# A change to a kernel

A Trainium2 kernel in Tile for eight cores. Each change is traced through the code before it is run; then its result is given, and at the end why.

## The inputs

From the reference program:

~~~python
D_MODEL = 2048
BATCH = 1
SEQ = 256
DEPTH = 2
ROPE_THETA = 10000.0
LN_EPS = 1e-5
RET_HEADS = 4
RET_HEAD_DIM = 256
RET_WIDTH = RET_HEADS * RET_HEAD_DIM
RET_CHUNK = 128
CONV_CHANNELS = D_MODEL - RET_WIDTH
CONV_TAPS = 31
EVEN_IN = 4 * RET_WIDTH + 2 * CONV_CHANNELS
DSA_HEADS = 16
DSA_HEAD_DIM = D_MODEL // DSA_HEADS
DSA_KV_HEADS = 4
IDX_HEADS = 16
IDX_DIM = 64
TOPK_MAX = 256
QUERY_BLOCK = 128
ODD_IN = DSA_HEADS * DSA_HEAD_DIM + 2 * DSA_KV_HEADS * DSA_HEAD_DIM + IDX_HEADS * IDX_DIM + IDX_DIM + IDX_HEADS
N_EXPERTS = 16
N_GROUPS = 4
EXPERTS_PER_GROUP = N_EXPERTS // N_GROUPS
TOP_K = 2
EXPERT_FF = 512
N_EVEN = (DEPTH + 1) // 2
N_ODD = DEPTH // 2
DEEPNORM_ALPHA = (2 * DEPTH) ** 0.25
DEEPNORM_BETA = (8 * DEPTH) ** -0.25
kernel_name = 'hybrid_retention_conformer_dsa_moe'
f32 = jnp.float32
_drawn_inputs = setup_float32
def setup_float32(seed: int = 0) -> dict:
    key = jax.random.key(0)
    ks = jax.random.split(key, 18)
    def nrm(k, shape, scale):
        return jax.random.normal(k, shape, f32) * scale
    return {
        'x': nrm(ks[0], (BATCH, SEQ, D_MODEL), 1.0),
        'even_w_in': nrm(ks[1], (N_EVEN, D_MODEL, EVEN_IN), D_MODEL ** -0.5),
        'even_ret_gn_g': 1.0 + nrm(ks[2], (N_EVEN, RET_WIDTH), 0.02),
        'even_conv_w': nrm(ks[3], (N_EVEN, CONV_TAPS, CONV_CHANNELS), CONV_TAPS ** -0.5),
        'even_conv_b': nrm(ks[4], (N_EVEN, CONV_CHANNELS), 0.02),
        'even_conv_ln_g': 1.0 + nrm(ks[5], (N_EVEN, CONV_CHANNELS), 0.02),
        'even_conv_ln_b': nrm(ks[6], (N_EVEN, CONV_CHANNELS), 0.02),
        'even_w_out': nrm(ks[7], (N_EVEN, D_MODEL, D_MODEL), D_MODEL ** -0.5 * DEEPNORM_BETA),
        'odd_w_in': nrm(ks[8], (N_ODD, D_MODEL, ODD_IN), D_MODEL ** -0.5),
        'odd_w_out': nrm(ks[9], (N_ODD, DSA_HEADS * DSA_HEAD_DIM, D_MODEL), (DSA_HEADS * DSA_HEAD_DIM) ** -0.5 * DEEPNORM_BETA),
        'mix_ln_g': 1.0 + nrm(ks[10], (DEPTH, D_MODEL), 0.02),
        'mix_ln_b': nrm(ks[11], (DEPTH, D_MODEL), 0.02),
        'moe_w_gu': nrm(ks[12], (DEPTH, N_EXPERTS, D_MODEL, 2 * EXPERT_FF), D_MODEL ** -0.5),
        'moe_w_down': nrm(ks[13], (DEPTH, N_EXPERTS, EXPERT_FF, D_MODEL), EXPERT_FF ** -0.5 * DEEPNORM_BETA),
        'ffn_ln_g': 1.0 + nrm(ks[14], (DEPTH, D_MODEL), 0.02),
        'ffn_ln_b': nrm(ks[15], (DEPTH, D_MODEL), 0.02),
        'router_w': nrm(ks[16], (D_MODEL, N_EXPERTS), D_MODEL ** -0.5),
        'router_b': nrm(ks[17], (N_EXPERTS,), 0.01),
    }
def setup_float32(seed=0):
    import zlib
    import numpy as np
    out = dict(_drawn_inputs(seed))
    spreads = {}
    factors = {'even_ret_gn_g': 4.18,
     'even_conv_ln_b': 2.804,
     'even_conv_b': 3.498,
     'even_conv_ln_g': 3.01}
    for name, (base, spread) in spreads.items():
        noise = np.random.default_rng([zlib.crc32(name.encode()), seed]).standard_normal(out[name].shape)
        drawn = base * np.exp(spread * noise) if base else spread * noise
        out[name] = __import__('jax').numpy.asarray(drawn.astype(out[name].dtype))
    for name, factor in factors.items():
        out[name] = (out[name] * factor).astype(out[name].dtype)
    return out
def setup_inputs():
    return {k: jnp.asarray(v).astype(jnp.bfloat16) for k, v in setup_float32(0).items()}
~~~

## The kernel

This version passes the check below.

~~~python
import numpy as np
import ml_dtypes
import concourse.bass as bass
from concourse import mybir
BF = mybir.dt.bfloat16
F32 = mybir.dt.float32
F16 = mybir.dt.float16
ALU = mybir.AluOpType
ACT = mybir.ActivationFunctionType
AX = mybir.AxisListType
ALPHA = 4.0 ** 0.25
EPS = 1e-5
GROUPS = [list(range(8))]
NEG = -1e30
def input_shard_spec():
    return {
        "moe_w_gu": (None, ("core_a", "core_b", "hbm"), None, None),
        "moe_w_down": (None, ("core_a", "core_b", "hbm"), None, None),
        "odd_w_out": (None, ("core_a", "core_b", "hbm"), None),
    }
def _tables():
    t = {}
    f32 = np.float32
    bf = ml_dtypes.bfloat16
    sel = np.zeros((128, 2, 32), f32)
    for R in range(8):
        for p in range(16):
            for b in range(2):
                sel[R * 16 + p, b, b * 16 + p] = 1.0
    i = np.arange(128)
    def rot(n):
        m = np.zeros((n, n), f32)
        for d in range(n // 2):
            m[d + n // 2, d] = -1.0
            m[d, d + n // 2] = 1.0
        return m
    z64 = np.zeros((64, 64), f32)
    rot64 = np.block([[rot(64), z64], [z64, rot(64)]])
    dup = np.concatenate([np.eye(64, dtype=f32)] * 2, 1)
    rotdup = np.concatenate([rot(64)] * 2, 1)
    pad = np.zeros((64, 128), f32)
    selj = np.zeros((128, 128), f32)
    for j in range(4):
        selj[j] = (i // 16) % 4 == j
    t["id"] = np.eye(128).astype(bf)
    t["tb"] = np.concatenate([np.triu(np.ones((128, 128)), 1), sel.reshape(128, 64), rot64,
                              np.concatenate([dup, pad]), np.concatenate([rotdup, pad]), rot(128), selj], 1).astype(bf)
    pos = np.arange(256).astype(f32)
    def cs(half):
        inv = (10000.0 ** (-np.arange(half, dtype=np.float64) / half)).astype(f32)
        ang = pos[:, None] * inv[None, :]
        return np.cos(ang.astype(np.float64)).T.astype(f32), np.sin(ang.astype(np.float64)).T.astype(f32)
    t["rope"] = np.concatenate(cs(128), 1).astype(f32)
    t["rope64"] = np.concatenate([np.tile(m, (2, 1)) for m in cs(64)], 1).astype(f32)
    t["rope32"] = np.concatenate([np.tile(m, (4, 1)) for m in cs(32)], 1).astype(f32)
    blk = ((i[:, None] % 16 == i[None, :] % 16) & (i[:, None] // 64 == i[None, :] // 64)) / 2048.0
    t["tf"] = np.concatenate([blk, np.tile(np.arange(64)[None] - 1000.0, (128, 1))], 1).astype(f32)
    dec = np.zeros((8, 128, 2, 256), f32)
    q = np.arange(256)
    for r in range(8):
        lg = np.log(1.0 - 2.0 ** (-5.0 - (r // 2)))
        for kt in range(2):
            k = kt * 128 + np.arange(128)
            d = q[None, :] - k[:, None]
            dec[r, :, kt, :] = np.where(d >= 0, np.exp(np.maximum(d, 0) * lg), 0.0)
    own = np.zeros((8, 128, 64), f32)
    selh = np.zeros((8, 128, 2), f32)
    cm = np.zeros((8, 32, 256), f32)
    for r in range(8):
        for p in range(16):
            for b in range(2):
                own[r, 16 * r + p, b * 32 + b * 16 + p] = 1.0
        for hh in range(2):
            selh[r, 64 + 2 * r + hh, hh] = 1.0
        for a in range(2):
            for p in range(16):
                T = a * 128 + r * 16 + p
                cm[r, a * 16 + p] = np.where(np.arange(256) <= T, 0.0, NEG)
    t["dec"] = np.concatenate([dec.reshape(8, 128, 512)[:, :, np.r_[0:256, 384:512]], selh], 2).astype(f32)
    t["own"] = own.astype(bf)
    t["cmask"] = cm
    return t
def kernel(tc, ins, outs):
    from contextlib import ExitStack
    with ExitStack() as es:
        es.enter_context(tc.manual_schedule())
        _body(tc, ins, outs, es)
def _body(tc, ins, outs, es):
    from contextlib import ExitStack
    nc = tc.nc
    x = ins["x"][0]
    out = outs[0]
    T = {k: nc.inline_tensor(v, name="tb_" + k) for k, v in _tables().items()}
    cp = es.enter_context(tc.sbuf_pool(name="const", bufs=1))
    wp = es.enter_context(tc.sbuf_pool(name="wts", bufs=13))
    ap_ = es.enter_context(tc.sbuf_pool(name="acts", bufs=1))
    sp = es.enter_context(tc.sbuf_pool(name="small", bufs=2))
    pp = es.enter_context(tc.psum_pool(name="ps", bufs=8))
    p0_open = ExitStack()
    p0 = p0_open.enter_context(tc.sbuf_pool(name="phase0", bufs=1))
    V, S, G, PE = nc.vector, nc.scalar, nc.gpsimd, nc.tensor
    def psum(shape, dt=F32):
        return pp.tile(shape, dt, name="ps", tag="ps")
    flip = [0]
    def evac(o, i):
        flip[0] ^= 1
        if flip[0]:
            V.tensor_copy(o, i)
        else:
            S.copy(o, i)
    def warm(n, rhs):
        ps = psum([128, 512])
        for i in range(n):
            PE.matmul(ps[:], lhsT=ident, rhs=rhs, start=True, stop=True)
    ld = nc.sync.dma_start
    gld = nc.gpsimd.dma_start
    xt = ap_.tile([128, 2, 2048], BF, name="xt", tag="htok")
    for i in range(2):
        for a in range(2):
            ld(out=xt[:, a, i * 1024:(i + 1) * 1024], in_=x[a * 128:(a + 1) * 128, i * 1024:(i + 1) * 1024])
    ident_t = cp.tile([128, 128], BF, name="ident")
    ld(out=ident_t[:], in_=T["id"][:])
    ident = ident_t[:]
    pid = nc.sync.partition_id()
    head = pid // 2
    pidv = nc.vector.partition_id()
    pidg = nc.gpsimd.partition_id()
    def rowb(nm, src, n=128):
        t = p0.tile([128, n], BF, name="rb_" + nm)
        gld(out=t[:], in_=src.broadcast_to([128, n]))
        return t
    cw = p0.tile([31, 128], BF, name="cw")
    gld(out=cw[:], in_=ins["even_conv_w"][0][:, bass.ds(pidg * 128, 128)])
    cb = p0.tile([1, 128], BF, name="cb")
    gld(out=cb[:], in_=ins["even_conv_b"][:, bass.ds(pidg * 128, 128)])
    cl_g = rowb("clg", ins["even_conv_ln_g"][:, bass.ds(pidg * 128, 128)])
    cl_b = rowb("clb", ins["even_conv_ln_b"][:, bass.ds(pidg * 128, 128)])
    gn_g = rowb("gng", ins["even_ret_gn_g"][:, bass.ds(pidg * 128, 128)])
    own = p0.tile([128, 64], BF, name="own")
    gld(out=own[:], in_=T["own"][:].rearrange("r p q -> p r q")[:, bass.ds(pidg, 1)].rearrange("p o q -> p (o q)"))
    stream = []
    def wld(out, in_):
        stream.append((out, in_))
    def pump(n=10 ** 6):
        for o_, i_ in stream[:n]:
            ld(out=o_, in_=i_)
        del stream[:n]
    def hold(ap):
        t = sp.tile([1, 4], ap.dtype, name="hold")
        ld(out=t[:], in_=ap)
    def wseg(src, offs, n, kk=0):
        t = wp.tile([128, 16, 256], BF, name="ring", tag="ring")
        kk = 512 // n
        for c, off in enumerate(offs):
            sl = slice(off, off + n) if isinstance(off, int) else bass.ds(off, n)
            for i in range(0, 16, kk):
                wld(out=t[:, i:i + kk, c * n:(c + 1) * n], in_=src[:, i:i + kk, sl])
        return t
    def wrows(srcs):
        t = wp.tile([128, 2, 2048], BF, name="ring", tag="ring")
        for i, sr in enumerate(srcs):
            for c in range(4):
                wld(out=t[:, i, c * 512:(c + 1) * 512], in_=sr[:, c * 512:(c + 1) * 512])
        return t
    ew = ins["even_w_in"][0].rearrange("(k p) c -> p k c", p=128)
    w_gab = wseg(ew, [pid * 128 + 4096, pid * 128 + 5120], 128)
    w_q = wseg(ew, [head * 256], 256)
    pump()
    rope0 = p0.tile([128, 512], F32, name="rope0")
    ld(out=rope0[:], in_=T["rope"][:])
    rcos, rsin = rope0[:, 0:256], rope0[:, 256:512]
    pump()
    tb = cp.tile([128, 832], BF, name="tb")
    ld(out=tb[:], in_=T["tb"][:])
    tri = tb[:, 0:128]
    sel = tb[:, 128:192].rearrange("p (b m) -> p b m", b=2)
    rot64, dup, rotdup, rot128, selj = (tb[:, o:o + 128] for o in (192, 320, 448, 576, 704))
    w_k = wseg(ew, [head * 256 + 1024], 256)
    pump()
    dec = p0.tile([128, 386], F32, name="dec")
    ld(out=dec[:], in_=T["dec"][:].rearrange("r p q -> p r q")[:, bass.ds(pid, 1)].rearrange("p o q -> p (o q)"))
    selh = cp.tile([128, 2], F32, name="selh")
    w_v = wseg(ew, [head * 256 + 2048], 256)
    w_g = wseg(ew, [pid * 128 + 3072], 128)
    wo = ins["even_w_out"][0]
    w_o0 = wrows([wo[bass.ds(pid * 128 + 1024, 128), :], wo[bass.ds(pid * 128, 128), :]])
    pump()
    tf = cp.tile([128, 192], F32, name="tf")
    ld(out=tf[:], in_=T["tf"][:])
    blk, iota = tf[:, 0:128], tf[:, 128:192]
    rw = cp.tile([128, 16, 16], BF, name="rw")
    ld(out=rw[:], in_=ins["router_w"].rearrange("(c p) e -> p c e", p=128))
    rb = cp.tile([32, 16], BF, name="rb")
    ld(out=rb[:], in_=ins["router_b"][:].unsqueeze(0).broadcast_to([32, 16]))
    def moe_weights(l):
        W = [[{}, []] for e in range(2)]
        for e in range(2):
            gu = ins["moe_w_gu"][l, e].rearrange("(k p) c -> p k c", p=128)
            for c in (0, 2, 1, 3):
                W[e][0][c] = wseg(gu, [c * 256], 256)
        for c in range(2):
            for e in range(2):
                dn = ins["moe_w_down"][l, e].rearrange("(k p) c -> p k c", p=128)
                W[e][1].append(wrows([dn[:, c * 2 + i, :] for i in range(2)]))
        return W
    W0 = moe_weights(0)
    PUMP = [46, 12, 60, 12]
    pump(PUMP.pop(0))
    ones = cp.tile([128, 128], BF, name="ones")
    G.memset(ones[:], 1.0)
    mhalf = cp.tile([128, 2], F32, name="mhalf")
    G.memset(mhalf[:], -0.5)
    u = ap_.tile([128, 286], F16, name="u")
    G.memset(u[:, 0:30], 0.0)
    ident16 = cp.tile([128, 128], F16, name="ident16")
    V.tensor_copy(ident16[:], ident)
    identf = cp.tile([128, 128], F32, name="identf")
    V.tensor_copy(identf[:], ident)
    alphaI = cp.tile([128, 128], F32, name="alphaI")
    V.tensor_scalar(alphaI[:], ident, ALPHA, None, ALU.mult)
    def rstd_of(var_ap, n, eps):
        P = var_ap.shape[0]
        r = sp.tile([128, 2], F32, name="rsr")
        src = var_ap
        if eps is not None:
            v = sp.tile([128, 2], F32, name="rsv")
            V.tensor_scalar(v[:P, :n], var_ap, eps, None, ALU.add)
            src = v[:P, :n]
        G.tensor_tensor(r[:P, :n], src, mhalf[:P, :n], ALU.pow)
        return r
    def silu2(o, h_ap, shape, other=None):
        n = int(np.prod(shape[1:]))
        t = sp.tile([128, 512], F32, name="sg", tag="s2")
        tv = t[:shape[0], :n]
        S.activation(tv, h_ap, ACT.Tanh, scale=0.5)
        if other is None:
            V.scalar_tensor_tensor(o, tv, 1.0, h_ap, ALU.add, ALU.mult)
        else:
            V.scalar_tensor_tensor(tv, tv, 1.0, h_ap, ALU.add, ALU.mult)
            V.scalar_tensor_tensor(o, tv, 0.5, other, ALU.mult, ALU.mult)
    xT = ap_.tile([128, 16, 256], BF, name="xT", tag="xT")
    for g4 in range(4):
        ps = psum([128, 4, 256], BF)
        for c in range(4):
            for a in range(2):
                PE.transpose(ps[:, c, a * 128:(a + 1) * 128], xt[:, a, (g4 * 4 + c) * 128:(g4 * 4 + c + 1) * 128], ident)
        evac(xT[:, g4 * 4:(g4 + 1) * 4, :], ps[:])
    cwf_ps = psum([128, 31], BF)
    PE.transpose(cwf_ps[:], cw[:], ident_t[:31, :31])
    cwT = p0.tile([128, 31], F32, name="cwT")
    V.tensor_copy(cwT[:], cwf_ps[:])
    diag = ap_.tile([128, 32, 128], BF, name="diag", tag="parth")
    for t in range(31):
        if t % 3:
            V.tensor_scalar(diag[:, t, :], ident, cwT[:, t:t + 1], None, ALU.mult)
        else:
            S.activation(diag[:, t, :], ident, ACT.Copy, scale=cwT[:, t:t + 1])
    def projT(w, c0):
        ps = psum([128, 256])
        for k in range(16):
            PE.matmul(ps[:], lhsT=w[:, k, c0:c0 + 128], rhs=xT[:, k, :], start=k == 0, stop=k == 15)
        return ps
    ps_gb = projT(w_gab, 128)
    ps_ga = projT(w_gab, 0)
    sg = sp.tile([128, 512], F32, name="sg", tag="s2")
    S.activation(sg[:, :256], ps_gb[:], ACT.Tanh, scale=0.5)
    V.tensor_scalar(sg[:, :256], sg[:, :256], 0.5, 0.5, ALU.mult, ALU.add)
    V.tensor_tensor(u[:, 30:286], sg[:, :256], ps_ga[:], ALU.mult)
    q1 = projT(w_q, 0)
    ps_cv = psum([128, 2, 128])
    cstat = p0.tile([128, 2, 6], F32, name="cstat")
    cy = p0.tile([128, 2, 128], F32, name="cy")
    for a in range(2):
        for t in range(31):
            PE.matmul(ps_cv[:, a, :], lhsT=u[:, a * 128 + t:a * 128 + t + 128], rhs=diag[:, t, :], start=t == 0, stop=False)
        PE.matmul(ps_cv[:, a, :], lhsT=ones[0:1, :], rhs=cb[:], start=False, stop=True)
    for a in range(2):
        V.bn_stats(cstat[:, a, :], ps_cv[:, a, :])
    S.copy(cy[:], ps_cv[:])
    cst_r = p0.tile([128, 8, 12], F32, name="cstr")
    with tc.collective(replica_groups=GROUPS, shared_outs=[cst_r[:]], sems=1) as cc:
        (s0,) = cc.sems
        inc = cc.remote_dma_broadcast_einops(cst_r[:], cstat[:].rearrange("p a s -> p (a s)"), remote_sem=s0, repeat="R p f -> S p R f")
        cc.wait_inc(s0, inc, acquire=[cst_r[:]])
    def rope_feat(ps1, ps2, nm):
        o = p0.tile([128, 2, 256], F16, name=nm)
        t = [sp.tile([128, 256], F32, name="rt", tag="s1", bufs=4) for _ in range(4)]
        V.tensor_tensor(t[0][:], ps1[:], rcos, ALU.mult)
        V.tensor_tensor(t[3][:], ps1[:], rsin, ALU.mult)
        V.tensor_tensor(t[1][:], ps2[:], rsin, ALU.mult)
        V.tensor_tensor(t[2][:], ps2[:], rcos, ALU.mult)
        V.tensor_tensor(o[:, 0, :], t[0][:], t[1][:], ALU.subtract)
        V.tensor_tensor(o[:, 1, :], t[2][:], t[3][:], ALU.add)
        return o
    q2 = projT(w_q, 128)
    qT = rope_feat(q1, q2, "qT")
    k1, k2 = projT(w_k, 0), projT(w_k, 128)
    kT = rope_feat(k1, k2, "kT")
    vs = p0.tile([128, 2, 256], F16, name="vs")
    for a in range(2):
        ps = psum([128, 256])
        for k in range(16):
            PE.matmul(ps[:], lhsT=xT[:, k, a * 128:(a + 1) * 128], rhs=w_v[:, k, :], start=k == 0, stop=k == 15)
        S.copy(vs[:, a, :], ps[:])
    mixT = p0.tile([128, 2, 256], F16, name="mixT")
    cmv = p0.tile([128, 2, 2], F32, name="cmv")
    cst_v = cst_r[:].rearrange("p r (a s) -> p a r s", a=2)
    cst_c = p0.tile([128, 2, 48], F32, name="cstc")
    for a in range(2):
        V.tensor_copy(cst_c[:, a].rearrange("p (r s) -> p r s", r=8), cst_v[:, a])
    for a in range(2):
        V.bn_aggr(cmv[:, a, :], cst_c[:, a])
    crs = rstd_of(cmv[:, :, 1], 2, EPS)
    gnh = p0.tile([128, 128], F32, name="gnh")
    V.tensor_scalar(gnh[:], gn_g[:], 0.5, None, ALU.mult)
    zc = sp.tile([128, 2, 128], F32, name="cz", tag="s1", bufs=4)
    for a in range(2):
        V.tensor_scalar(zc[:, a], cy[:, a, :], cmv[:, a, 0:1], crs[:, a:a + 1], ALU.subtract, ALU.mult)
    V.tensor_tensor(zc[:], zc[:], cl_g[:].unsqueeze(1).broadcast_to([128, 2, 128]), ALU.mult)
    V.tensor_tensor(zc[:], zc[:], cl_b[:].unsqueeze(1).broadcast_to([128, 2, 128]), ALU.add)
    cvo = p0.tile([128, 2, 128], F16, name="cvo")
    silu2(cvo[:].rearrange("p a d -> p (a d)"), zc[:].rearrange("p a d -> p (a d)"), [128, 256])
    PT = p0.tile([128, 2, 256], F16, name="PT")
    for kt in range(2):
        q0 = kt * 128
        ps = psum([128, 256])
        for f in range(2):
            PE.matmul(ps[:, q0:256], lhsT=kT[:, f, kt * 128:(kt + 1) * 128], rhs=qT[:, f, q0:256], start=f == 0, stop=f == 1)
        V.scalar_tensor_tensor(PT[:, kt, q0:256], ps[:, q0:256], 2.0 ** -10, dec[:, kt * 256:kt * 128 + 256], ALU.mult, ALU.mult)
    ps_g = psum([128, 2, 128])
    for a in range(2):
        for k in range(16):
            PE.matmul(ps_g[:, a, :], lhsT=xT[:, k, a * 128:(a + 1) * 128], rhs=w_g[:, k, :128], start=k == 0, stop=k == 15)
    yps = []
    for a in range(2):
        ps = psum([128, 256])
        for kt in range(a + 1):
            PE.matmul(ps[:], lhsT=PT[:, kt, a * 128:(a + 1) * 128], rhs=vs[:, kt, :], start=kt == 0, stop=kt == a)
        yps.append(ps)
    pt = psum([128, 256], F16)
    for a in range(2):
        PE.transpose(pt[:, a * 128:(a + 1) * 128], cvo[:, a], ident16[:])
    S.mul(mixT[:, 1, :], pt[:], 0.5)
    mv = p0.tile([128, 2, 2], F32, name="rmv")
    sgg = p0.tile([128, 2, 128], F32, name="sgg")
    for a in range(2):
        st = sp.tile([128, 6], F32, name="rst")
        V.bn_stats(st[:], yps[a][:])
        V.bn_aggr(mv[:, a, :], st[:])
    rr = rstd_of(mv[:, :, 1], 2, EPS / 4096.0)
    lnr = ap_.tile([4, 8, 512], BF, name="lnr", tag="xT")
    for m in range(2):
        for i, s_ in enumerate("gb"):
            gld(out=lnr[:, m * 4 + i * 2:m * 4 + i * 2 + 2, :], in_=ins[("mix", "ffn")[m] + "_ln_" + s_].rearrange("l (j f) -> j l f", j=4))
    silu2(sgg[:].rearrange("p a d -> p (a d)"), ps_g[:].rearrange("p a d -> p (a d)"), [128, 256])
    V.tensor_tensor(sgg[:], sgg[:], gnh[:].unsqueeze(1).broadcast_to([128, 2, 128]), ALU.mult)
    hoff = (pidv % 2) * 128
    ro = p0.tile([128, 2, 128], F16, name="ro")
    yn = sp.tile([128, 2, 128], F32, name="ryn", tag="s1", bufs=4)
    pt = psum([128, 256], F16)
    for a in range(2):
        V.scalar_tensor_tensor(yn[:, a], yps[a][:, bass.ds(hoff, 128)], mv[:, a, 0:1], sgg[:, a], ALU.subtract, ALU.mult)
    for a in range(2):
        V.tensor_scalar(ro[:, a], yn[:, a], rr[:, a:a + 1], None, ALU.mult)
    def alloc_part(nm):
        t = ap_.tile([128, 2, 2, 1024], F16, name=nm, tag="parth")
        return [t[:, nh] for nh in range(2)]
    def out_tile(lhs, ws, part, nh, a, n, ps=None, i0=0):
        ps = psum([128, 512]) if ps is None else ps
        c0 = nh * 1024 + n * 512
        for i in range(i0, len(ws)):
            PE.matmul(ps[:], lhsT=lhs[i][:, a * 128:(a + 1) * 128], rhs=ws[i][:, c0:c0 + 512], start=i == 0, stop=i == len(ws) - 1)
        evac(part[nh][:, a, n * 512:(n + 1) * 512], ps[:])
    def out_proj(lhs, ws, part, nh):
        for a in range(2):
            for n in range(2):
                out_tile(lhs, ws, part, nh, a, n)
    def resid(res):
        pss = [psum([128, 256]) for _ in range(2)]
        for f in range(2):
            PE.matmul(pss[f][:], lhsT=alphaI[:], rhs=res[:, f * 256:(f + 1) * 256], start=True, stop=False)
        return pss
    def a2a_ln(part, ps, l, i, nm, dt=F16, hb_first=False):
        rt = ap_.tile([128, 2, 2, 1024], F16, name="recv", tag="recv")
        recv = [rt[:, nh] for nh in range(2)]
        with tc.collective(replica_groups=GROUPS, shared_outs=recv, sems=2) as cc:
            for nh in range(2):
                inc = cc.remote_dma_broadcast_einops(recv[nh], part[nh], remote_sem=cc.sems[nh], rearrange="R (S p) a f -> S (R p) a f", sizes={"S": 8})
            for nh in range(2):
                cc.wait_inc(cc.sems[nh], inc, acquire=[recv[nh]])
        if stream:
            hold(recv[1][0:1, 0, 0:4])
            pump(PUMP.pop(0))
        for nh in range(2):
            for b in range(2):
                for f in range(2):
                    for a in range(2):
                        g = a * 2 + nh
                        c0 = b * 512 + f * 256
                        PE.matmul(ps[f][g * 32:(g + 1) * 32, :], lhsT=sel[:, b, :], rhs=recv[nh][:, a, c0:c0 + 256], start=False, stop=b == 1, tile_position=(0, g * 32))
        mv = sp.tile([128, 2, 2], F32, name="lmv")
        sq = sp.tile([128, 512], F32, name="sq", tag="s2")
        S.activation(sq[:, 0:256], ps[0][:], ACT.Square, accum_out=mv[:, 0, 1:2])
        V.reduce_sum(mv[:, 1, 0:1], ps[1][:], axis=AX.X)
        S.activation(sq[:, 256:512], ps[1][:], ACT.Square, accum_out=mv[:, 1, 1:2])
        V.reduce_sum(mv[:, 0, 0:1], ps[0][:], axis=AX.X)
        p2 = psum([128, 2])
        for f in range(2):
            PE.matmul(p2[:], lhsT=blk, rhs=mv[:, f], start=f == 0, stop=f == 1)
        mm = sp.tile([128, 2], F32, name="lmm")
        V.tensor_copy(mm[:], p2[:])
        ms = sp.tile([128, 1], F32, name="lms")
        V.tensor_tensor(ms[:], mm[:, 0:1], mm[:, 0:1], ALU.mult)
        v = sp.tile([128, 1], F32, name="lv")
        V.scalar_tensor_tensor(v[:], mm[:, 1:2], EPS, ms[:], ALU.add, ALU.subtract)
        r = rstd_of(v[:], 1, None)
        hp = sp.tile([128, 512], F32, name="hp", tag="s2")
        for f in range(2):
            sl = slice(f * 256, f * 256 + 256)
            V.scalar_tensor_tensor(hp[:, sl], ps[f][:], mm[:, 0:1], lt[i][:, l, sl], ALU.subtract, ALU.mult)
        hb = sp.tile([128, 512], dt, name="hb", tag="s3", bufs=3)
        if dt == BF:
            for f in range(2):
                sl = slice(f * 256, f * 256 + 256)
                V.scalar_tensor_tensor(hb[:, sl], hp[:, sl], r[:, 0:1], lt[i][:, 2 + l, sl], ALU.mult, ALU.add)
            return None, hb
        h = ap_.tile([128, 512], F32, name=nm)
        if hb_first:
            V.scalar_tensor_tensor(hb[:], hp[:], r[:, 0:1], lt[i][:, 2 + l], ALU.mult, ALU.add)
        V.scalar_tensor_tensor(h[:], hp[:], r[:, 0:1], lt[i][:, 2 + l], ALU.mult, ALU.add)
        if not hb_first:
            S.copy(hb[:], h[:])
        return h, hb
    GATHER = dict(repeat="R (a j p) f -> S (R p) a j f", sizes={"j": 4, "a": 2})
    def gather_route(h, hb, l):
        ht = ap_.tile([128, 2, 4, 512], F16, name="ht", tag="htok")
        gr = ap_.tile([128, 2, 2], F32, name="gater", tag="gater")
        with tc.collective(replica_groups=GROUPS, shared_outs=[ht[:], gr[:]], sems=2) as cc:
            inc = cc.remote_dma_broadcast_einops(ht[:], hb[:], remote_sem=cc.sems[0], **GATHER)
            gate, ps_r = route(h, hb, l)
            inc2 = cc.remote_dma_broadcast_einops(gr[:], gate[:], remote_sem=cc.sems[1], rearrange="R (a p) (S e) -> S (R p) a e", sizes={"S": 8, "a": 2})
            cc.wait_inc(cc.sems[1], inc2, acquire=[gr[:]])
            cc.wait_inc(cc.sems[0], inc, acquire=[ht[:]])
        if stream:
            hold(ht[0:1, 0, 0, 0:4])
            pump(PUMP.pop(0))
        return ht, gr, ps_r
    def route(h, hb, l):
        hT_ = sp.tile([128, 4, 128], F32, name="rhT", tag="s2")
        hv = hT_[:].rearrange("p c (j a t) -> p a c j t", j=4, a=2)
        for q in range(2):
            pt = psum([128, 256])
            for c in range(2):
                PE.transpose(pt[:, c * 128:(c + 1) * 128], h[:, (q * 2 + c) * 128:(q * 2 + c + 1) * 128], identf[:])
            pv = pt[:].rearrange("p (c a j t) -> p a c j t", c=2, a=2, j=4)
            for a in range(2):
                (V.tensor_copy if q else S.copy)(hv[:, a, q * 2:q * 2 + 2], pv[:, a])
        lg = psum([32, 16])
        n = 0
        for c in range(4):
            for j in range(4):
                PE.matmul(lg[:], lhsT=hT_[:, c, j * 32:(j + 1) * 32], rhs=rwf[:, j * 4 + c, :], start=n == 0, stop=n == 15)
                n += 1
        ps_r = resid(h)
        warm(6, hb[:])
        th = sp.tile([32, 16], F32, name="th")
        S.activation(th[:], lg[:], ACT.Tanh, scale=0.5)
        sl = sp.tile([32, 4, 4], F32, name="sl")
        V.scalar_tensor_tensor(sl[:].rearrange("p g y -> p (g y)"), th[:], 0.5, rbh[:], ALU.mult, ALU.add)
        aff = sp.tile([32, 4, 4], F32, name="aff")
        V.tensor_scalar(aff[:].rearrange("p g y -> p (g y)"), th[:], 0.5, 0.5, ALU.mult, ALU.add)
        gt = sp.tile([32, 4, 4, 4], F32, name="r_gt")
        V.tensor_tensor(gt[:], sl[:].unsqueeze(2).broadcast_to([32, 4, 4, 4]), sl[:].unsqueeze(3).broadcast_to([32, 4, 4, 4]), ALU.is_gt)
        cnt = sp.tile([32, 4, 4], F32, name="r_cnt")
        V.reduce_sum(cnt[:].rearrange("p g y -> p (g y)"), gt[:].rearrange("p g y z -> p (g y) z"), axis=AX.X)
        t2 = sp.tile([32, 4, 4], F32, name="r_t2")
        V.scalar_tensor_tensor(t2[:], cnt[:], 1.5, sl[:], ALU.is_lt, ALU.mult)
        ta = sp.tile([32, 4, 4], F32, name="r_ta")
        V.scalar_tensor_tensor(ta[:], cnt[:], 1.5, aff[:], ALU.is_lt, ALU.mult)
        gs = sp.tile([32, 4], F32, name="r_gs")
        V.reduce_sum(gs[:], t2[:], axis=AX.X)
        gm = sp.tile([32, 1], F32, name="r_gm")
        V.reduce_max(gm[:], gs[:], axis=AX.X)
        mk = sp.tile([32, 4, 4], F32, name="r_mk")
        ws = sp.tile([32, 1], F32, name="r_ws")
        V.scalar_tensor_tensor(mk[:], gs[:].unsqueeze(2).broadcast_to([32, 4, 4]), gm[:, 0:1], ta[:], ALU.is_ge, ALU.mult, accum_out=ws[:])
        wr = sp.tile([32, 1], F32, name="r_wr")
        V.reciprocal(wr[:], ws[:])
        gate = sp.tile([32, 16], F32, name="r_gate")
        V.tensor_scalar(gate[:], mk[:].rearrange("p g y -> p (g y)"), wr[:, 0:1], None, ALU.mult)
        return gate, ps_r
    def moe(ht, gr, W, part):
        m = sp.tile([128, 2, 2], BF, name="m_m")
        V.tensor_scalar(m[:], gr[:], 0.0, None, ALU.is_gt)
        pps = psum([128, 2, 2])
        PE.matmul(pps[:, 0, :], lhsT=tri, rhs=m[:, 0, :], start=True, stop=True)
        PE.matmul(pps[:, 1, :], lhsT=ones[:], rhs=m[:, 0, :], start=True, stop=False)
        PE.matmul(pps[:, 1, :], lhsT=tri, rhs=m[:, 1, :], start=False, stop=True)
        pos = sp.tile([128, 4], F32, name="m_pos")
        V.scalar_tensor_tensor(pos[:], m[:].rearrange("p a e -> p (a e)"), -1000.0, pps[:].rearrange("p a e -> p (a e)"), ALU.mult, ALU.add)
        P = sp.tile([128, 2, 2, 64], BF, name="m_P")
        Pf = P[:].rearrange("p a e s -> p (a e) s")
        V.tensor_tensor(Pf, iota.unsqueeze(1).broadcast_to([128, 4, 64]), pos[:].unsqueeze(2).broadcast_to([128, 4, 64]), ALU.is_equal)
        Pg = sp.tile([128, 2, 128], F16, name="m_Pg")
        V.tensor_tensor(Pg[:].rearrange("p a (e s) -> p (a e) s", e=2), Pf, gr[:].rearrange("p a e -> p (a e)").unsqueeze(2).broadcast_to([128, 4, 64]), ALU.mult)
        Pa = P[:].rearrange("p a e s -> p a (e s)")
        xg = ap_.tile([128, 16, 128], F16, name="m_xg", tag="xT")
        hv = ht[:].rearrange("p a j f -> p a (j f)")
        for c4 in range(4):
            ps = psum([128, 4, 128])
            for c in range(4):
                for a in range(2):
                    PE.matmul(ps[:, c, :], lhsT=hv[:, a, (c4 * 4 + c) * 128:(c4 * 4 + c + 1) * 128], rhs=Pa[:, a, :], start=a == 0, stop=a == 1)
            evac(xg[:, c4 * 4:(c4 + 1) * 4, :], ps[:])
        GT = sp.tile([128, 256], F16, name="m_GT")
        pg = psum([128, 256], F16)
        for a in range(2):
            PE.transpose(pg[:, a * 128:(a + 1) * 128], Pg[:, a, :], ident16[:])
        S.copy(GT[:], pg[:])
        ysb = ap_.tile([128, 2048], F16, name="m_y", tag="m_y")
        acts = []
        for e in range(2):
            gts = W[e][0]
            act = sp.tile([128, 4, 64], F16, name="m_act")
            for hf in range(2):
                pa = psum([128, 2, 64])
                pb = psum([128, 2, 64])
                for ps, c in ((pa, hf), (pb, 2 + hf)):
                    for m2 in range(2):
                        for k in range(16):
                            PE.matmul(ps[:, m2, :], lhsT=gts[c][:, k, m2 * 128:(m2 + 1) * 128], rhs=xg[:, k, e * 64:(e + 1) * 64], start=k == 0, stop=k == 15)
                silu2(act[:, hf * 2:hf * 2 + 2, :].rearrange("p a b -> p (a b)"), pa[:].rearrange("p a b -> p (a b)"), [128, 128], other=pb[:].rearrange("p a b -> p (a b)"))
            acts.append(act)
        dps = {}
        def down(n, ks):
            if n not in dps:
                dps[n] = psum([128, 512])
            for k in ks:
                for e in range(2):
                    dn = W[e][1]
                    PE.matmul(dps[n][e * 64:(e + 1) * 64, :], lhsT=acts[e][:, k, :], rhs=dn[k // 2][:, k % 2, n * 512:(n + 1) * 512], start=k == 0, stop=k == 3, tile_position=(0, e * 64))
            if 3 in ks:
                evac(ysb[:, n * 512:(n + 1) * 512], dps[n][:])
        down(0, (0, 1))
        down(1, (0, 1))
        down(0, (2, 3))
        down(1, (2, 3))
        down(2, range(4))
        out_proj([GT], [ysb], part, 0)
        down(3, range(4))
        out_proj([GT], [ysb], part, 1)
    part = alloc_part("part0")
    lhs, ws = [mixT[:, 1, :], mixT[:, 0, :]], [w_o0[:, 0, :], w_o0[:, 1, :]]
    tiles = [(nh, a, n) for nh in range(2) for a in range(2) for n in range(2)]
    early = {}
    for t in tiles[:5]:
        nh, a, n = t
        early[t] = psum([128, 512])
        PE.matmul(early[t][:], lhsT=lhs[0][:, a * 128:(a + 1) * 128], rhs=ws[0][:, nh * 1024 + n * 512:nh * 1024 + n * 512 + 512], start=True, stop=False)
    xo = ap_.tile([128, 512], F32, name="xo")
    ps = psum([128, 512])
    for g in range(4):
        for b in range(2):
            a, j = g // 2, (g % 2) * 2 + b
            PE.matmul(ps[g * 32:(g + 1) * 32, :], lhsT=own[:, b * 32:(b + 1) * 32], rhs=xt[:, a, j * 512:(j + 1) * 512], start=b == 0, stop=b == 1, tile_position=(0, g * 32))
    S.copy(xo[:], ps[:])
    for a in range(2):
        PE.transpose(pt[:, a * 128:(a + 1) * 128], ro[:, a], ident16[:])
        V.tensor_copy(mixT[:, 0, a * 128:(a + 1) * 128], pt[:, a * 128:(a + 1) * 128])
    for t in tiles:
        nh, a, n = t
        if t in early:
            out_tile(lhs, ws, part, nh, a, n, early[t], 1)
        else:
            out_tile(lhs, ws, part, nh, a, n)
    lt = []
    for i in range(2):
        t = cp.tile([128, 4, 512], BF, name=f"lt{i}")
        for c in range(4):
            ps = psum([128, 512])
            PE.matmul(ps[:], lhsT=selj[0:4, :], rhs=lnr[:, i * 4 + c, :], start=True, stop=True)
            S.copy(t[:, c, :], ps[:])
        lt.append(t)
    rwf = cp.tile([128, 16, 16], F32, name="rwf")
    V.tensor_copy(rwf[:], rw[:])
    rbh = cp.tile([32, 16], F32, name="rbh")
    V.tensor_scalar(rbh[:], rb[:], 0.5, None, ALU.add)
    self_ = cp.tile([128, 2, 32], F32, name="self")
    V.tensor_copy(self_[:], sel)
    V.tensor_copy(selh[:], dec[:, 384:386])
    ps_r = resid(xo)
    warm(2, xt[:, 0, 0:512])
    p0_open.close()
    p1 = es.enter_context(tc.sbuf_pool(name="attn", bufs=1))
    rp32 = p1.tile([128, 512], F32, name="rp32")
    wld(out=rp32[:], in_=T["rope32"][:])
    ow = ins["odd_w_in"][0].rearrange("(k p) c -> p k c", p=128)
    wA = wp.tile([128, 16, 256], BF, name="ring", tag="ring")
    for i in range(4):
        wld(out=wA[:, i * 4:(i + 1) * 4, 128:208], in_=ow[:, i * 4:(i + 1) * 4, 4096:4176])
    for i in range(4):
        wld(out=wA[:, i * 4:(i + 1) * 4, 0:128], in_=ow[:, i * 4:(i + 1) * 4, bass.ds(pid * 128 + 3072, 128)])
    wq1 = wseg(ow, [pid * 256], 256)
    rp64 = p1.tile([128, 512], F32, name="rp64")
    wld(out=rp64[:], in_=T["rope64"][:])
    wkv = wseg(ow, [head * 128 + 2048, head * 128 + 2560], 128)
    cmk = p1.tile([32, 256], F32, name="cmk")
    wld(out=cmk[:], in_=T["cmask"][:].rearrange("r p q -> p r q")[:, bass.ds(pid, 1)].rearrange("p o q -> p (o q)"))
    w_o1 = wrows([ins["odd_w_out"][0][i * 128:(i + 1) * 128, :] for i in range(2)])
    W1 = moe_weights(1)
    h, hb = a2a_ln(part, ps_r, 0, 0, "h0")
    ht, gr, ps_r = gather_route(h, hb, 0)
    part = alloc_part("part1")
    moe(ht, gr, W0, part)
    h, hb = a2a_ln(part, ps_r, 0, 1, "o0", hb_first=True)
    pt = psum([128, 512], F16)
    for c in range(4):
        PE.transpose(pt[:, c * 128:(c + 1) * 128], hb[:, c * 128:(c + 1) * 128], ident16[:])
    hTo = sp.tile([128, 512], F16, name="hTo", tag="s3", bufs=3)
    S.copy(hTo[:], pt[:])
    hT = ap_.tile([128, 8, 512], F16, name="hT", tag="htok")
    with tc.collective(replica_groups=GROUPS, shared_outs=[hT[:]], sems=1) as cc:
        (s,) = cc.sems
        inc = cc.remote_dma_broadcast_einops(hT[:], hTo[:], remote_sem=s, repeat="R p f -> S p R f")
        cc.wait_inc(s, inc, acquire=[hT[:]])
    hold(hT[0:1, 0, 0:4])
    pump()
    ps_r = resid(h)
    warm(5, hb[:])
    hTv = hT[:].rearrange("p R (c a j t) -> p c j a R t", c=4, j=4, a=2)
    def projF(w, c0, M, mid=None):
        ps = psum([128, 256])
        i = 0
        for j in range(4):
            if j == 2 and mid is not None:
                mid()
            for c in range(4):
                PE.matmul(ps[:M, :], lhsT=w[:, j * 4 + c, c0:c0 + M], rhs=hTv[:, c, j], start=i == 0, stop=i == 15)
                i += 1
        return ps
    def rope_sum(o, x_, r_, tab):
        t1 = sp.tile([128, 256], F32, name="rp1", tag="s1", bufs=4)
        t2 = sp.tile([128, 256], F32, name="rp2", tag="s1", bufs=4)
        V.tensor_tensor(t1[:], x_, tab[:, 0:256], ALU.mult)
        V.tensor_tensor(t2[:], r_, tab[:, 256:512], ALU.mult)
        V.tensor_tensor(o, t1[:], t2[:], ALU.add)
    ps_k = projF(wA, 128, 80)
    kx = p1.tile([64, 256], F16, name="kx")
    V.tensor_copy(kx[:], ps_k[:64, :])
    kw = sp.tile([80, 256], F32, name="kw", tag="s1", bufs=4)
    S.copy(kw[:], ps_k[:80, :])
    ps_kd = [psum([128, 256]) for _ in range(2)]
    ps_w = psum([128, 2, 2])
    def kdup():
        for i, m in enumerate((dup, rotdup)):
            PE.matmul(ps_kd[i][:], lhsT=m[0:64, :], rhs=kx[:], start=True, stop=True)
        for a in range(2):
            PE.matmul(ps_w[:, a, :], lhsT=kw[:, a * 128:(a + 1) * 128], rhs=selh[0:80, :], start=True, stop=True)
    ps_q = projF(wA, 0, 128, mid=lambda: kdup())
    qx = p1.tile([128, 256], F16, name="qx")
    S.copy(qx[:], ps_q[:])
    ps_qr = psum([128, 256])
    PE.matmul(ps_qr[:], lhsT=rot64, rhs=qx[:], start=True, stop=True)
    kiT = p1.tile([128, 256], F16, name="kiT")
    rope_sum(kiT[:], ps_kd[0][:], ps_kd[1][:], rp32)
    wi = p1.tile([128, 2, 2], F32, name="wi")
    V.tensor_copy(wi[:], ps_w[:])
    qiT = p1.tile([128, 256], F16, name="qiT")
    rope_sum(qiT[:], ps_q[:], ps_qr[:], rp32)
    ps_q0 = projF(wq1, 0, 128)
    pss = [psum([128, 2, 256]) for hh in range(2)]
    for a in range(2):
        for hh in range(2):
            PE.matmul(pss[hh][:, a, :], lhsT=qiT[hh * 64:(hh + 1) * 64, a * 128:(a + 1) * 128], rhs=kiT[hh * 64:(hh + 1) * 64, :], start=True, stop=True)
    scp = p1.tile([128, 2, 256], F32, name="scp")
    for a in range(2):
        r1 = sp.tile([128, 256], F32, name="scr1", tag="s1", bufs=4)
        S.activation(r1[:], pss[1][:, a, :], ACT.Relu)
        t0 = sp.tile([128, 256], F32, name="sct0", tag="s1", bufs=4)
        V.tensor_scalar(t0[:], pss[0][:, a, :], 0.0, wi[:, a, 0:1], ALU.max, ALU.mult)
        V.scalar_tensor_tensor(scp[:, a, :], r1[:], wi[:, a, 1:2], t0[:], ALU.mult, ALU.add)
    scr = p1.tile([128, 2, 256], F32, name="scr")
    with tc.collective(replica_groups=GROUPS, shared_outs=[scr[:]], sems=1) as cc:
        (s,) = cc.sems
        inc = cc.remote_dma_broadcast_einops(scr[:], scp[:], remote_sem=s, rearrange="R (S p) a f -> S (R p) a f", sizes={"S": 8})
        cc.wait_inc(s, inc, acquire=[scr[:]])
    aqT = p1.tile([128, 2, 256], F16, name="aqT")
    akT = p1.tile([128, 256], F16, name="akT")
    def rot_in(ps, scale):
        x16 = p1.tile([128, 256], F16, name="x16", bufs=3)
        S.activation(x16[:], ps[:], ACT.Copy, scale=scale)
        return x16
    def rot_mm(x16):
        ps = psum([128, 256])
        PE.matmul(ps[:], lhsT=rot128, rhs=x16[:], start=True, stop=True)
        return ps
    x0 = rot_in(ps_q0, 128.0 ** -0.5)
    ps_q1 = projF(wq1, 128, 128)
    x1 = rot_in(ps_q1, 128.0 ** -0.5)
    r0 = rot_mm(x0)
    rope_sum(aqT[:, 0, :], x0[:], r0[:], rp64)
    ps_ak = projF(wkv, 0, 128)
    xk = rot_in(ps_ak, 1.0)
    r1 = rot_mm(x1)
    rope_sum(aqT[:, 1, :], x1[:], r1[:], rp64)
    ps_sc = psum([32, 256])
    for a in range(2):
        PE.matmul(ps_sc[:], lhsT=self_[:, a, :], rhs=scr[:, a, :], start=a == 0, stop=a == 1)
    rk = rot_mm(xk)
    cmk2 = p1.tile([32, 256], F32, name="cmk2")
    V.tensor_scalar(cmk2[:], cmk[:], NEG, None, ALU.add)
    wk = p1.tile([32, 256], F32, name="wk")
    V.tensor_tensor(wk[:], ps_sc[:], cmk[:], ALU.add)
    for i in range(8):
        m8 = sp.tile([32, 8], F32, name="m8")
        V.max(out=m8[:], in_=wk[:])
        V.match_replace(out=wk[:], in_to_replace=m8[:], in_values=wk[:], imm_value=-3e38)
    V.tensor_scalar(wk[:], wk[:], -2e38, -NEG, ALU.is_le, ALU.mult)
    bo = p1.tile([32, 256], BF, name="bo")
    V.tensor_tensor(bo[:], wk[:], cmk2[:], ALU.add)
    bias = p1.tile([128, 2, 256], BF, name="bias")
    with tc.collective(replica_groups=GROUPS, shared_outs=[bias[:]], sems=1) as cc:
        (s,) = cc.sems
        inc = cc.remote_dma_broadcast_einops(bias[:], bo[:], remote_sem=s, repeat="R (a p) f -> S (R p) a f", sizes={"a": 2})
        cc.wait_inc(s, inc, acquire=[bias[:]])
    rope_sum(akT[:], xk[:], rk[:], rp64)
    ps_v = projF(wkv, 128, 128)
    vx = p1.tile([128, 256], F16, name="vx")
    S.copy(vx[:], ps_v[:])
    av = p1.tile([128, 2, 128], F16, name="av")
    pt = psum([128, 2, 128], F16)
    for a in range(2):
        PE.transpose(pt[:, a, :], vx[:, a * 128:(a + 1) * 128], ident16[:])
    S.copy(av[:], pt[:])
    warm(14, vx[:].unsqueeze(1).broadcast_to([128, 2, 256]))
    L = []
    for a in range(2):
        Wd = (a + 1) * 128
        ps = psum([128, 2, Wd])
        for hh in range(2):
            PE.matmul(ps[:, hh, :], lhsT=aqT[:, hh, a * 128:(a + 1) * 128], rhs=akT[:, :Wd], start=hh == 0, stop=False)
        L.append(ps)
    warm(2, akT[:].unsqueeze(1).broadcast_to([128, 2, 256]))
    Ps, oT = [], ap_.tile([128, 2, 256], F16, name="oT")
    for a in range(2):
        Wd = (a + 1) * 128
        PE.matmul(L[a][:], lhsT=ident, rhs=bias[:, a, :Wd].unsqueeze(1).broadcast_to([128, 2, Wd]), start=False, stop=True)
    for a in range(2):
        Wd = (a + 1) * 128
        nm = sp.tile([128, 2], F32, name="anm")
        V.reduce_max(nm[:], L[a][:], axis=AX.X, negate=True)
        Pb = sp.tile([128, 2, 256], F16, name="aP")
        sm = sp.tile([128, 2], F32, name="asm")
        for hh in range(2):
            S.activation(Pb[:, hh, :Wd], L[a][:, hh, :], ACT.Exp, bias=nm[:, hh:hh + 1], accum_out=sm[:, hh:hh + 1])
        Ps.append((Pb, sm))
    part = alloc_part("part2")
    lhs, ws = [oT[:, 0, :], oT[:, 1, :]], [w_o1[:, 0, :], w_o1[:, 1, :]]
    PTs = p1.tile([128, 2, 2, 2, 128], F16, name="aPT")
    for a in range(2):
        Wd = (a + 1) * 128
        Pb, sm = Ps[a]
        ri = sp.tile([128, 2], F32, name="ari")
        V.reciprocal(ri[:], sm[:])
        for hh in range(2):
            V.tensor_scalar(Pb[:, hh, :Wd], Pb[:, hh, :Wd], ri[:, hh:hh + 1], None, ALU.mult)
        pt = psum([128, 2, 2, 128], F16)
        for hh in range(2):
            for st in range(a + 1):
                PE.transpose(pt[:, hh, st, :], Pb[:, hh, st * 128:(st + 1) * 128], ident16[:])
        V.tensor_copy(PTs[:, a, :, :a + 1, :], pt[:, :, :a + 1, :])
    def pv(a):
        po = psum([128, 2, 128])
        for st in range(a + 1):
            PE.matmul(po[:], lhsT=av[:, st, :], rhs=PTs[:, a, :, st, :], start=st == 0, stop=st == a)
        S.copy(oT[:, :, a * 128:(a + 1) * 128], po[:])
    pv(0)
    out_tile(lhs, ws, part, 0, 0, 0)
    pv(1)
    out_tile(lhs, ws, part, 0, 0, 1)
    out_tile(lhs, ws, part, 0, 1, 0)
    out_tile(lhs, ws, part, 0, 1, 1)
    out_proj(lhs, ws, part, 1)
    h, hb = a2a_ln(part, ps_r, 1, 0, "h1")
    ht, gr, ps_r = gather_route(h, hb, 1)
    part = alloc_part("part3")
    moe(ht, gr, W1, part)
    _, hb = a2a_ln(part, ps_r, 1, 1, "o1", BF)
    ht = ap_.tile([128, 2, 4, 512], BF, name="hout", tag="htok")
    ov = out[0].rearrange("(a q) (j f) -> q a j f", a=2, j=4)
    with tc.collective(replica_groups=GROUPS, shared_outs=[ht[:]], sems=2) as cc:
        for i in range(2):
            inc = cc.remote_dma_broadcast_einops(ht[:, :, :, i * 256:(i + 1) * 256], hb[:, i * 256:(i + 1) * 256], remote_sem=cc.sems[i], **GATHER)
        for i in range(2):
            cc.wait_inc(cc.sems[i], inc, acquire=[ht[:, :, :, i * 256:(i + 1) * 256]])
    for i in range(2):
        for a in range(2):
            nc.sync.dma_start(out=ov[:, a, :, i * 256:(i + 1) * 256], in_=ht[:, a, :, i * 256:(i + 1) * 256])
~~~

## The check

Each version is built for the chip and then run in the instruction-level simulator with its race detector on. The run must end, and the outputs must be finite and agree with the reference within bounds. A version can fail by a data race, a semaphore race, a deadlock, NaN or inf, wrong values, a read of memory that it has not written, or a refusal by the build. The simulator fills memory that was never written with NaN and refuses most reads of bytes that still belong to an earlier tile. Tile gives a tile its slot at its first write; tiles of one tag take their slots in the order in which the code first writes them, while other ready work may be reordered; a deadlock over slots is found when the kernel is built. The race detector takes semaphore waits and drains, with what follows from them, as order. Queue order serves between TensorE's matmuls and transposes, except in the row-tile case below; on another engine it does not order a compute instruction's write after an earlier compute instruction's read, whatever the distance. It also counts as data races, when nothing orders them, two engines on one PSUM bank and 32-partition quadrant, reads included; two matmuls from different row tiles of one tiling mode into one bank and quadrant; and two Pool instructions in which different Q7 cores both read or both write the same 16 partitions, the cores being counted from each operand's start partition. A wait on an engine's compute instruction covers its earlier compute instructions. Most reads of SBUF or PSUM bytes last written under another tensor's name are refused, padding included.

## Change 1, to the kernel above

~~~diff
--- before.py
+++ after.py
@@ -99,7 +99,13 @@
     p0_open = ExitStack()
     p0 = p0_open.enter_context(tc.sbuf_pool(name="phase0", bufs=1))
     V, S, G, PE = nc.vector, nc.scalar, nc.gpsimd, nc.tensor
+    rotation = []
     def psum(shape, dt=F32):
+        if rotation and dt == F32:
+            t = rotation.pop(0)
+            rotation.append(t)
+            v = t[:, 0:int(np.prod(shape[1:]))]
+            return v.rearrange("p (a b) -> p a b", a=shape[1]) if len(shape) == 3 else v
         return pp.tile(shape, dt, name="ps", tag="ps")
     flip = [0]
     def evac(o, i):
@@ -204,7 +210,7 @@
                 W[e][1].append(wrows([dn[:, c * 2 + i, :] for i in range(2)]))
         return W
     W0 = moe_weights(0)
-    PUMP = [46, 12, 60, 12]
+    PUMP = [46, 12, 46, 14]
     pump(PUMP.pop(0))
     ones = cp.tile([128, 128], BF, name="ones")
     G.memset(ones[:], 1.0)
@@ -365,16 +371,20 @@
     def alloc_part(nm):
         t = ap_.tile([128, 2, 2, 1024], F16, name=nm, tag="parth")
         return [t[:, nh] for nh in range(2)]
-    def out_tile(lhs, ws, part, nh, a, n, ps=None, i0=0):
+    def out_tile(lhs, ws, part, nh, a, n, ps=None, i0=0, add=False):
         ps = psum([128, 512]) if ps is None else ps
         c0 = nh * 1024 + n * 512
         for i in range(i0, len(ws)):
             PE.matmul(ps[:], lhsT=lhs[i][:, a * 128:(a + 1) * 128], rhs=ws[i][:, c0:c0 + 512], start=i == 0, stop=i == len(ws) - 1)
-        evac(part[nh][:, a, n * 512:(n + 1) * 512], ps[:])
-    def out_proj(lhs, ws, part, nh):
+        o = part[nh][:, a, n * 512:(n + 1) * 512]
+        if add:
+            V.tensor_tensor(o, o, ps[:], ALU.add)
+        else:
+            evac(o, ps[:])
+    def out_proj(lhs, ws, part, nh, add=False):
         for a in range(2):
             for n in range(2):
-                out_tile(lhs, ws, part, nh, a, n)
+                out_tile(lhs, ws, part, nh, a, n, add=add)
     def resid(res):
         pss = [psum([128, 256]) for _ in range(2)]
         for f in range(2):
@@ -498,6 +508,28 @@
         PE.matmul(pps[:, 1, :], lhsT=tri, rhs=m[:, 1, :], start=False, stop=True)
         pos = sp.tile([128, 4], F32, name="m_pos")
         V.scalar_tensor_tensor(pos[:], m[:].rearrange("p a e -> p (a e)"), -1000.0, pps[:].rearrange("p a e -> p (a e)"), ALU.mult, ALU.add)
+        pcn = psum([128, 2])
+        for a in range(2):
+            PE.matmul(pcn[:], lhsT=ones[:], rhs=m[:, a, :], start=a == 0, stop=a == 1)
+        moe_slots(ht, gr, W, part, pos, 0)
+        cf = sp.tile([1, 1], F32, name="m_cf")
+        V.reduce_max(cf[:], pcn[0:1, :], axis=AX.X)
+        ci = sp.tile([1, 1], mybir.dt.int32, name="m_ci")
+        V.tensor_copy(ci[:], cf[:])
+        cnt = nc.values_load(ci[:], engines=(mybir.EngineType.PE, mybir.EngineType.Activation, mybir.EngineType.DVE), min_val=0, max_val=256)
+        with tc.If(cnt > 64, preferred_fallthrough_block=False):
+            for i in range(5):
+                rotation.append(pp.tile([128, 512], F32, name="ps", tag="ps"))
+            moe_slots(ht, gr, W, part, pos, 64)
+            with tc.If(cnt > 128, preferred_fallthrough_block=False):
+                moe_slots(ht, gr, W, part, pos, 128)
+                moe_slots(ht, gr, W, part, pos, 192)
+            rotation.clear()
+    def moe_slots(ht, gr, W, part, pos, base):
+        if base:
+            p2 = sp.tile([128, 4], F32, name="m_pos2")
+            V.tensor_scalar(p2[:], pos[:], -float(base), None, ALU.add)
+            pos = p2
         P = sp.tile([128, 2, 2, 64], BF, name="m_P")
         Pf = P[:].rearrange("p a e s -> p (a e) s")
         V.tensor_tensor(Pf, iota.unsqueeze(1).broadcast_to([128, 4, 64]), pos[:].unsqueeze(2).broadcast_to([128, 4, 64]), ALU.is_equal)
@@ -518,6 +550,7 @@
             PE.transpose(pg[:, a * 128:(a + 1) * 128], Pg[:, a, :], ident16[:])
         S.copy(GT[:], pg[:])
         ysb = ap_.tile([128, 2048], F16, name="m_y", tag="m_y")
+        add = base > 0
         acts = []
         for e in range(2):
             gts = W[e][0]
@@ -546,9 +579,9 @@
         down(0, (2, 3))
         down(1, (2, 3))
         down(2, range(4))
-        out_proj([GT], [ysb], part, 0)
+        out_proj([GT], [ysb], part, 0, add)
         down(3, range(4))
-        out_proj([GT], [ysb], part, 1)
+        out_proj([GT], [ysb], part, 1, add)
     part = alloc_part("part0")
     lhs, ws = [mixT[:, 1, :], mixT[:, 0, :]], [w_o0[:, 0, :], w_o0[:, 1, :]]
     tiles = [(nh, a, n) for nh in range(2) for a in range(2) for n in range(2)]
~~~

### Trace

1. The hunks in order.
 - `rotation = []` and a new branch in `psum`: F32 requests may return views of held tiles of tag "ps" (8 banks).
 - `PUMP` goes from [46, 12, 60, 12] to [46, 12, 46, 14]: which ring loads are issued at which point.
 - `out_tile` and `out_proj` gain `add`, a DVE add into `part` (F16, tag "parth").
 - `moe` gains a count `pcn` (one bank), `m_cf` and `m_ci`, a `values_load` on PE, Activation and DVE, and two nested `tc.If` blocks. Its rest becomes `moe_slots(..., base)` with `m_pos2`.

2. Does the pump split still load everything, and can a load before the branch wait for tiles that the branch reads? `wseg` with n=256 makes 8 entries, with two offsets of 128 it makes 2×4=8, and `wrows` makes 8. Six even-layer tiles (1 to 6) are pumped fully. `W0` is tiles 7 to 18, entries 0 to 95. The first pump issues 0..45, the second 46..57, the third 58..103. Of those 46, 38 finish `W0`, entry 96 is `rp32`, and 97..103 are seven of the eight loads of `wA`.

3. `wA` is ring tile 19, so with 13 slots it takes the slot of tile 6, `w_o0`, whose last readers precede the first `a2a_ln`. `wq1` is tile 20 and needs the slot of tile 7, the first `W0` tile, which the If reads. Its entries are 105..112, and the third pump stops at 103. The old 60 would have reached 117 and put loads waiting for `W0` ahead of the branch. The fourth pump, inside `a2a_ln` after `moe`, issues 104..117, beginning with the last load of `wA`; the first use of `wA` comes after the bare `pump()` that issues the rest. Nothing is lost: 58..117 was one pump before, and 104 to the end still follows.

4. For layer 1, tiles 32 to 34 of the ring take the slots of `wA`, `wq1` and `wkv`, all last read in the attention, before the second `moe`. No ring load then waits on the second If. `PUMP` is popped three more times and `if stream` is false later.

5. Do PSUM slots suffice in the branch? Live across `moe` are the two `ps_r` tiles from `resid(h)`. Five rotation tiles make 7, and `pg` in F16 bypasses the rotation (`dt == F32`) and takes the eighth. `pps` and `pcn` are last read before or at the branch entry (`pos`, `m_cf`). First writes go: rotation 0 to 3 for `xg`, then `pg`, then rotation 4 for the first `pa`. Pool order would be rotation 0..3, pg, rotation 4: all eight fit whatever the order. The later `pg` tiles of the nested block follow `S.copy(GT[:], pg[:])`, which frees the previous one.

6. Can a rotating bank be overwritten while still needed? One `moe_slots` makes 24 F32 requests: 4 for `xg`, 8 for `pa`/`pb`, 3 for `down` 0..2, 4, 1, 4. Starting at 0: `xg` 0..3; pairs (4,0), (1,2), (3,4), (0,1); `down(0)`=2, `down(1)`=3, `down(2)`=4; `out_proj` 0,1,2,3; `down(3)`=4; `out_proj` 0,1,2,3. Bank 2 is evacuated to `ysb` in the second `down(0)` call before the third out tile is written. The next call starts at index 4, its predecessor `down(3)` long evacuated. No two open groups share a bank and quadrant, and dependencies on one tile order the PE write after the DVE or ACT read.

7. Do the views keep their shapes? [128,4,128] gives columns 0:512 split a=4; [128,2,64] gives 0:128 split a=2; [128,512] stays flat. `ps[:]`, `pa[:].rearrange(...)` and `dps[n][e * 64:(e + 1) * 64, :]` all act on an access pattern as on a tile. Partition 0..127 is written before each read, the two halves of `down` by e=0 and e=1.

8. Are the count and its consumers legal? `pcn` adds `ones` times `m[:, 0]` and `m[:, 1]` with start at a=0, stop at a=1, so every partition holds both experts' totals, exact integers. DVE takes the maximum of `pcn[0:1, :]`, a single PSUM input, and casts it to int32 in SBUF. The register load covers PE, Activation and DVE. Inside the If, `moe_slots` uses only `V`, `S`, `PE` and `evac`; no Pool instruction or DMA appears, so no other engine needs the value.

9. Are the later slots arithmetically right? A selected token has `pos` = rank − 1000 and `iota` runs −1000..−937. Subtracting 64 sends ranks 64..127 onto these slots. An unselected token has `pos` in 0..256, at lowest −192 after subtracting 192, so it never matches. `add` sums into `part` in F32 inside the engine and stores F16. A core with at most 64 tokens skips the blocks and keeps the former result.

10. Do cores that branch differently upset a collective? The exchanges stand outside the If, so increments stay equal on every core. `part` is read by the remote DMA after the If; Tile schedules an If as one unit and generates the semaphores. `xg`, `ysb` and "parth" have one slot each: a second `xg` follows the last matmul on the first, while `part` is the same tile.

11. Space: wts 106,496 B per partition; acts 46,668; const 14,320; small 19,320; attn 21,008 (larger than phase0). The sum is 207,812 B. The Trainium skill's SBUF page gives about 208 KiB usable, 212,992 B. The new tiles add 2×(16+4+4)=48 B, or 192 B if each is padded to 32 B. It fits.

12. Neighbours: `cf` and `ci` are chained on DVE and read by three sequencers through tracked tiles, so the wait is Tile's. The open `ps_r` groups across the branch sit in their own two banks, and no matmul in the branch can clear their bits, because the skill's PSUM page limits the clearing to the written bank and quadrants.

13. Weighing. The riskiest new access is the read of the `W0` ring tiles inside the branch while loads wait for their slots; it is closed by the third pump ending at entry 103, one short of completing `wA`, and by the fourth pump standing after `moe`. Second is the PSUM budget, exactly 8 of 8. What remains is the builder's treatment of a nested If under manual scheduling, on which the printed lines show no fault. The forecast is a pass.

Verdict before the run: it passes the check (chance of passing: 76 in 100).

### Result

The version deadlocked.

~~~text
concourse.bass_interp.DeadlockException: Deadlock detected!
Tile ps_1409 (needed by I-1408, BassTileConditionalBlock from kernel.py::520) is waiting for a slot of tag 'ps' (without tag= or offset=, a tile's tag is its name) of pool 'ps' (bufs=8); only 2 of that tag's slots are held (by ps_896, ps_897), but this control-flow block can't start until as many are free as its body uses.
If the tiles on a line above must be live at the same time, raise bufs= for their tag or give some of them another tag.
Core 0, ins I-2543, InstRemoteDMABroadcastHostgenTriggerAnt from kernel.py::398 deadlocked waiting for instruction I-1767, InstTensorTensor from kernel.py::381 to complete in instruction I-2543
Core 0, ins I-2543, InstRemoteDMABroadcastHostgenTriggerAnt from kernel.py::398 deadlocked waiting for instruction I-1771, InstTensorTensor from kernel.py::381 to complete in instruction I-2543
Core 0, ins I-2544, InstRemoteDMABroadcastHostgenTriggerAnt from kernel.py::398 deadlocked waiting
~~~

## Trying a fix

The message says that the outer `tc.If` block cannot start: tag 'ps' has 8 slots, ps_896 and ps_897 (likely the two `ps_r` tiles) hold 2, and the block wants as many free as its body uses. Six are free. The body creates five rotation tiles and, because `dt == F32` excludes it, one F16 `pg` in each of the three `moe_slots` calls: 5 + 3 = 8. Step 5 counted one `pg`, relying on reuse after `S.copy(GT[:], pg[:])`. The five-tile loop together with the three `pg` requests set the fault off. The InstTensorTensor waits are likely its consequence. A repair can bring the body's tiles to at most six. Sharing one F16 tile removes two; a rotation of four leaves one slot spare. The message is cut at its end.

~~~diff
--- before.py
+++ after.py
@@ -519,12 +519,13 @@
         cnt = nc.values_load(ci[:], engines=(mybir.EngineType.PE, mybir.EngineType.Activation, mybir.EngineType.DVE), min_val=0, max_val=256)
         with tc.If(cnt > 64, preferred_fallthrough_block=False):
-            for i in range(5):
+            for i in range(4):
                 rotation.append(pp.tile([128, 512], F32, name="ps", tag="ps"))
-            moe_slots(ht, gr, W, part, pos, 64)
+            pgs = pp.tile([128, 256], F16, name="ps", tag="ps")
+            moe_slots(ht, gr, W, part, pos, 64, pgs)
             with tc.If(cnt > 128, preferred_fallthrough_block=False):
-                moe_slots(ht, gr, W, part, pos, 128)
-                moe_slots(ht, gr, W, part, pos, 192)
+                moe_slots(ht, gr, W, part, pos, 128, pgs)
+                moe_slots(ht, gr, W, part, pos, 192, pgs)
             rotation.clear()
-    def moe_slots(ht, gr, W, part, pos, base):
+    def moe_slots(ht, gr, W, part, pos, base, pg=None):
         if base:
             p2 = sp.tile([128, 4], F32, name="m_pos2")
@@ -546,5 +547,5 @@
             evac(xg[:, c4 * 4:(c4 + 1) * 4, :], ps[:])
         GT = sp.tile([128, 256], F16, name="m_GT")
-        pg = psum([128, 256], F16)
+        pg = psum([128, 256], F16) if pg is None else pg
         for a in range(2):
             PE.transpose(pg[:, a * 128:(a + 1) * 128], Pg[:, a, :], ident16[:])
~~~

The body now creates 4 + 1 = 5 tiles of tag 'ps' against six free slots, by any way of counting. With four banks, the 24 requests return to bank 0; `down(0)`, `down(1)` and `down(2)` take banks 0, 1 and 2, and every reuse follows an evacuation in code order. The shared `pg` is rewritten only after `S.copy` reads it. A second fault in the nested block, such as another tag's slots, may have been hidden, but those tags hold nothing across the entry. Chance of passing: 80 in 100.

The patched version passed the check.

The run confirms that the block can start with four rotation tiles and one shared `pgs`; the patched version was not run on a chip. The patch cures the fault and keeps both If blocks. It gives up one rotation bank and separate `pg` tiles.

## Why change 1 failed

The rule that decides the case comes from the message: a control-flow block waits at its entry for the slots that its body uses, so a release inside the body does not lower what the entry asks for. The message does not print the number, but the most live at once in the body is six, five rotation tiles and one `pg`, and six slots were free: the block asked for more than that peak. Before the change `moe` stood outside any If: each tile waited for its slot alone, and a released slot could be taken for the next `pg`. In the base 0 call that still holds.

On a chip. The build stops while the instructions are being ordered, so no program exists and nothing reaches a chip.

The trace in hindsight. Step 5 went wrong. It let the later `pg` tiles follow `S.copy(GT[:], pg[:])`, "which frees the previous one", and so counted a peak of live tiles. Step 10 had itself said that Tile schedules an If as one unit. Counting the tiles made under the two `tc.If` lines, against the slots left beside `ps_r`, would have shown the shortage.

Step 13 repeated "exactly 8 of 8", and its remark on the nested If, "on which the printed lines show no fault", was false for the same reason.

Step 10's reuse of the one slot for `xg` is borne out. The patched version still makes three `xg` tiles of tag "xT" in the body, in a pool with `bufs=1`, and passes. Likely the block asks for no more slots than the tag has, and no other tile holds that slot at the entry; tag "ps" differs in having two slots held across it.

Step 6 counted rightly: 4 + 8 + 3 + 4 + 1 + 4 is 24, and with 24 requests over five banks the next call starts at index 4, as it says. Step 3's last entry of the third pump, 103, is also right, 58 + 46 − 1.

To carry over. When pool tiles are made inside a Tile If and other tiles of that tag are held across it, count per tag every tile the body makes, nested arms included, and keep that count within the slots left free: reuse inside the block is not safe to count on at its entry.
